# Feed-forward stage: timing of the first down-projection operand loads and of the early up-projection convolution steps

A Trainium2 kernel in Tile, reviewed for correctness before it was run.

## The reference

~~~python
import math
import jax, jax.numpy as jnp
from jax import lax
import numpy as np
D_MODEL = 1024
BATCH = 1
SEQ = 1024
DEPTH = 1
SSD_D_INNER = 1024
SSD_HEAD_DIM = 64
SSD_HEADS = SSD_D_INNER // SSD_HEAD_DIM
SSD_GROUPS = 2
SSD_D_STATE = 128
SSD_CONV = 4
SSD_CHUNK = 128
SSD_CONV_DIM = SSD_D_INNER + 2 * SSD_GROUPS * SSD_D_STATE
SSD_NORM_EPS = 1e-5
DA_HEADS = 8
DA_HEAD_DIM = 64
DA_WIDTH = DA_HEADS * 2 * DA_HEAD_DIM
ROPE_THETA = 500000.0
ROPE_DIM = DA_HEAD_DIM // 4
Q_BLOCK = 128
SUBLN_EPS = 1e-5
D_FF = 2816
FFN_CONV = 3
N_BRANCH = 2
NORM_EPS = 1e-6
IN_SPLITS = (
    SSD_D_INNER,
    SSD_D_INNER + SSD_CONV_DIM,
    SSD_D_INNER + SSD_CONV_DIM + SSD_HEADS,
    SSD_D_INNER + SSD_CONV_DIM + SSD_HEADS + DA_WIDTH,
    SSD_D_INNER + SSD_CONV_DIM + SSD_HEADS + 2 * DA_WIDTH,
    SSD_D_INNER + SSD_CONV_DIM + SSD_HEADS + 3 * DA_WIDTH,
)
IN_WIDTH = SSD_D_INNER + SSD_CONV_DIM + SSD_HEADS + 3 * DA_WIDTH + N_BRANCH * D_MODEL
kernel_name = 'hybrid_ssd_diffattn_gated_convffn'
def rms_norm(x, w, eps=NORM_EPS):
    xf = x.astype(jnp.float32)
    y = xf * lax.rsqrt(jnp.mean(xf * xf, axis=-1, keepdims=True) + eps)
    return (y * w.astype(jnp.float32)).astype(x.dtype)
def causal_dwconv(x, w, b):
    k, ch = w.shape
    y = lax.conv_general_dilated(x, w[:, None, :].astype(x.dtype), window_strides=(1,),
                                 padding=[(k - 1, 0)], dimension_numbers=('NWC', 'WIO', 'NWC'),
                                 feature_group_count=ch)
    return y + b.astype(x.dtype)
def rope_tables(seq):
    pos = jnp.arange(seq, dtype=jnp.float32)
    inv_freq = jnp.power(ROPE_THETA, -jnp.arange(0, ROPE_DIM, 2, dtype=jnp.float32) / ROPE_DIM)
    ang = pos[:, None] * inv_freq[None, :]
    return jnp.cos(ang), jnp.sin(ang)
def partial_rope(t, cos, sin):
    half = ROPE_DIM // 2
    r1 = t[..., :half].astype(jnp.float32)
    r2 = t[..., half:ROPE_DIM].astype(jnp.float32)
    cs, sn = cos[None, :, None, :], sin[None, :, None, :]
    rot = jnp.concatenate([r1 * cs - r2 * sn, r1 * sn + r2 * cs], axis=-1).astype(t.dtype)
    return jnp.concatenate([rot, t[..., ROPE_DIM:]], axis=-1)
def ssd_chunked(xs, dt, a, bm, cm):
    bsz, seq, nh, hp = xs.shape
    g, n = bm.shape[2], bm.shape[3]
    r = nh // g
    nc, l = seq // SSD_CHUNK, SSD_CHUNK
    xd = (xs.astype(jnp.float32) * dt[..., None]).reshape(bsz, nc, l, g, r, hp)
    la = (dt * a).reshape(bsz, nc, l, g, r)
    bc = bm.astype(jnp.float32).reshape(bsz, nc, l, g, n)
    cc = cm.astype(jnp.float32).reshape(bsz, nc, l, g, n)
    a_cum = jnp.cumsum(la, axis=2)
    seg = a_cum[:, :, :, None] - a_cum[:, :, None, :]
    causal = jnp.tril(jnp.ones((l, l), dtype=bool))[:, :, None, None]
    decay = jnp.exp(jnp.where(causal, seg, -jnp.inf))
    cb = jnp.einsum('bclgn,bcsgn->bclsg', cc, bc)
    y_diag = jnp.einsum('bclsgr,bcsgrp->bclgrp', cb[..., None] * decay, xd)
    decay_to_end = jnp.exp(a_cum[:, :, -1:] - a_cum)
    states = jnp.einsum('bclgn,bclgrp->bcgrpn', bc, xd * decay_to_end[..., None])
    chunk_decay = jnp.exp(a_cum[:, :, -1])
    def step(carry, inp):
        st, dec = inp
        return carry * dec[..., None, None] + st, carry
    init = jnp.zeros((bsz, g, r, hp, n), jnp.float32)
    _, prev = lax.scan(step, init, (jnp.swapaxes(states, 0, 1), jnp.swapaxes(chunk_decay, 0, 1)))
    prev = jnp.swapaxes(prev, 0, 1)
    y_off = jnp.einsum('bclgn,bcgrpn->bclgrp', cc, prev) * jnp.exp(a_cum)[..., None]
    return (y_diag + y_off).reshape(bsz, seq, nh, hp)
def ssd_branch(z, xbc, dt_raw, conv_w, conv_b, dt_bias, a_log, d_skip, norm_w):
    bsz, seq, _ = z.shape
    xbc = jax.nn.silu(causal_dwconv(xbc, conv_w, conv_b))
    xs, bm, cm = jnp.split(xbc, [SSD_D_INNER, SSD_D_INNER + SSD_GROUPS * SSD_D_STATE], axis=-1)
    xs = xs.reshape(bsz, seq, SSD_HEADS, SSD_HEAD_DIM)
    bm = bm.reshape(bsz, seq, SSD_GROUPS, SSD_D_STATE)
    cm = cm.reshape(bsz, seq, SSD_GROUPS, SSD_D_STATE)
    dt = jax.nn.softplus(dt_raw.astype(jnp.float32) + dt_bias.astype(jnp.float32))
    a = -jnp.exp(a_log.astype(jnp.float32))
    y = ssd_chunked(xs, dt, a, bm, cm)
    y = y + d_skip.astype(jnp.float32)[:, None] * xs.astype(jnp.float32)
    y = y.reshape(bsz, seq, SSD_D_INNER) * jax.nn.silu(z.astype(jnp.float32))
    yg = y.reshape(bsz, seq, SSD_GROUPS, SSD_D_INNER // SSD_GROUPS)
    yg = yg * lax.rsqrt(jnp.mean(yg * yg, axis=-1, keepdims=True) + SSD_NORM_EPS)
    return (yg.reshape(bsz, seq, SSD_D_INNER) * norm_w.astype(jnp.float32)).astype(z.dtype)
def diff_attention_branch(q, k, v, lq1, lk1, lq2, lk2, subln_w, cos, sin, lam_init):
    bsz, seq, _ = q.shape
    q = partial_rope(q.reshape(bsz, seq, 2 * DA_HEADS, DA_HEAD_DIM), cos, sin).transpose(0, 2, 1, 3)
    k = partial_rope(k.reshape(bsz, seq, 2 * DA_HEADS, DA_HEAD_DIM), cos, sin).transpose(0, 2, 1, 3)
    v = v.reshape(bsz, seq, DA_HEADS, 2 * DA_HEAD_DIM).transpose(0, 2, 1, 3)
    f32 = jnp.float32
    lam = (jnp.exp(jnp.sum(lq1.astype(f32) * lk1.astype(f32)))
           - jnp.exp(jnp.sum(lq2.astype(f32) * lk2.astype(f32))) + lam_init)
    scale = DA_HEAD_DIM ** -0.5
    outs = []
    for i in range(seq // Q_BLOCK):
        q0, q1 = i * Q_BLOCK, (i + 1) * Q_BLOCK
        s = jnp.einsum('bhqd,bhkd->bhqk', q[:, :, q0:q1], k[:, :, :q1]).astype(f32) * scale
        mask = jnp.arange(q1)[None, :] <= jnp.arange(q0, q1)[:, None]
        p = jax.nn.softmax(jnp.where(mask, s, -jnp.inf), axis=-1)
        p = p.reshape(bsz, DA_HEADS, 2, Q_BLOCK, q1)
        attn = (p[:, :, 0] - lam * p[:, :, 1]).astype(v.dtype)
        outs.append(jnp.einsum('bhqk,bhkd->bhqd', attn, v[:, :, :q1]))
    o = jnp.concatenate(outs, axis=2)
    o = rms_norm(o, subln_w, eps=SUBLN_EPS) * (1.0 - lam_init)
    return o.transpose(0, 2, 1, 3).reshape(bsz, seq, DA_WIDTH)
def setup_inputs(seed: int = 0) -> dict:
    key = jax.random.key(seed)
    ks = jax.random.split(key, 32)
    nrm = lambda k, shape, s: jax.random.normal(k, shape, jnp.float32) * s
    L = DEPTH
    dt0 = jnp.exp(jax.random.uniform(ks[7], (L, SSD_HEADS)) * (math.log(0.1) - math.log(0.001)) + math.log(0.001))
    return {
        'x': nrm(ks[0], (BATCH, SEQ, D_MODEL), 1.0),
        'c': nrm(ks[1], (BATCH, D_MODEL), 1.0),
        'w_ada': nrm(ks[2], (L, D_MODEL, 6 * D_MODEL), D_MODEL ** -0.5),
        'b_ada': nrm(ks[3], (L, 6 * D_MODEL), 0.02),
        'pre_norm1_w': 1.0 + nrm(ks[4], (L, D_MODEL), 0.05),
        'w_in': nrm(ks[5], (L, D_MODEL, IN_WIDTH), D_MODEL ** -0.5),
        'conv_ssd_w': nrm(ks[6], (L, SSD_CONV, SSD_CONV_DIM), SSD_CONV ** -0.5),
        'conv_ssd_b': nrm(ks[8], (L, SSD_CONV_DIM), 0.02),
        'dt_bias': dt0 + jnp.log(-jnp.expm1(-dt0)),
        'a_log': jnp.log(jax.random.uniform(ks[9], (L, SSD_HEADS), jnp.float32, 1.0, 16.0)),
        'd_skip': 1.0 + nrm(ks[10], (L, SSD_HEADS), 0.1),
        'ssd_norm_w': 1.0 + nrm(ks[11], (L, SSD_D_INNER), 0.05),
        'w_ssd_o': nrm(ks[12], (L, SSD_D_INNER, D_MODEL), SSD_D_INNER ** -0.5),
        'lambda_q1': nrm(ks[13], (L, DA_HEAD_DIM), 0.1),
        'lambda_k1': nrm(ks[14], (L, DA_HEAD_DIM), 0.1),
        'lambda_q2': nrm(ks[15], (L, DA_HEAD_DIM), 0.1),
        'lambda_k2': nrm(ks[16], (L, DA_HEAD_DIM), 0.1),
        'subln_w': 1.0 + nrm(ks[17], (L, 2 * DA_HEAD_DIM), 0.05),
        'w_attn_o': nrm(ks[18], (L, DA_WIDTH, D_MODEL), DA_WIDTH ** -0.5),
        'w_out': nrm(ks[19], (L, D_MODEL, D_MODEL), D_MODEL ** -0.5),
        'post_norm1_w': 1.0 + nrm(ks[20], (L, D_MODEL), 0.05),
        'pre_norm2_w': 1.0 + nrm(ks[21], (L, D_MODEL), 0.05),
        'w_up': nrm(ks[22], (L, D_MODEL, 2 * D_FF), D_MODEL ** -0.5),
        'conv_ffn_w': nrm(ks[23], (L, FFN_CONV, 2 * D_FF), FFN_CONV ** -0.5),
        'conv_ffn_b': nrm(ks[24], (L, 2 * D_FF), 0.02),
        'w_down': nrm(ks[25], (L, D_FF, D_MODEL), D_FF ** -0.5),
        'post_norm2_w': 1.0 + nrm(ks[26], (L, D_MODEL), 0.05),
    }
def reference(x, c, w_ada, b_ada, pre_norm1_w, w_in, conv_ssd_w, conv_ssd_b, dt_bias, a_log,
              d_skip, ssd_norm_w, w_ssd_o, lambda_q1, lambda_k1, lambda_q2, lambda_k2, subln_w,
              w_attn_o, w_out, post_norm1_w, pre_norm2_w, w_up, conv_ffn_w, conv_ffn_b, w_down,
              post_norm2_w):
    bsz, seq, _ = x.shape
    cos, sin = rope_tables(seq)
    for layer in range(DEPTH):
        lam_init = 0.8 - 0.6 * math.exp(-0.3 * layer)
        mod = jax.nn.silu(c) @ w_ada[layer] + b_ada[layer]
        sh1, sc1, g1, sh2, sc2, g2 = [m[:, None, :] for m in jnp.split(mod, 6, axis=-1)]
        h = rms_norm(x, pre_norm1_w[layer]) * (1.0 + sc1) + sh1
        proj = h @ w_in[layer]
        z, xbc, dt_raw, q, k, v, gates = jnp.split(proj, IN_SPLITS, axis=-1)
        y_ssd = ssd_branch(z, xbc, dt_raw, conv_ssd_w[layer], conv_ssd_b[layer], dt_bias[layer],
                           a_log[layer], d_skip[layer], ssd_norm_w[layer])
        y_att = diff_attention_branch(q, k, v, lambda_q1[layer], lambda_k1[layer], lambda_q2[layer],
                                      lambda_k2[layer], subln_w[layer], cos, sin, lam_init)
        gate_ssd, gate_att = jnp.split(jax.nn.sigmoid(gates), N_BRANCH, axis=-1)
        merged = gate_ssd * (y_ssd @ w_ssd_o[layer]) + gate_att * (y_att @ w_attn_o[layer])
        mix = merged @ w_out[layer]
        x = x + g1 * rms_norm(mix, post_norm1_w[layer])
        h2 = rms_norm(x, pre_norm2_w[layer]) * (1.0 + sc2) + sh2
        u = causal_dwconv(h2 @ w_up[layer], conv_ffn_w[layer], conv_ffn_b[layer])
        u_gate, u_val = jnp.split(u, 2, axis=-1)
        f = (jax.nn.gelu(u_gate, approximate=True) * u_val) @ w_down[layer]
        x = x + g2 * rms_norm(f, post_norm2_w[layer])
    return x
_drawn_inputs = setup_inputs
def setup_inputs(seed=0):
    import zlib
    import numpy as np
    out = dict(_drawn_inputs(seed))
    spreads = {}
    factors = {'conv_ssd_b': 7.216,
     'd_skip': 3.251,
     'lambda_q1': 5.786,
     'lambda_k1': 8.0,
     'lambda_q2': 5.696,
     'lambda_k2': 7.999,
     'subln_w': 3.504,
     'conv_ffn_b': 5.576}
    for name, (base, spread) in spreads.items():
        noise = np.random.default_rng([zlib.crc32(name.encode()), seed]).standard_normal(out[name].shape)
        drawn = base * np.exp(spread * noise) if base else spread * noise
        out[name] = __import__('jax').numpy.asarray(drawn.astype(out[name].dtype))
    for name, factor in factors.items():
        out[name] = (out[name] * factor).astype(out[name].dtype)
    return out
~~~

## The kernel before

This version passed the check below.

Parts that the change does not touch are left out, as marked.

~~~python
import math
from collections import deque
from contextlib import ExitStack
import numpy as np
import concourse.bass as bass
import concourse.tile as tile
from concourse import mybir
from concourse._compat import with_exitstack
F32 = mybir.dt.float32
F32R = mybir.dt.float32r
AF = mybir.ActivationFunctionType
ALU = mybir.AluOpType
AX = mybir.AxisListType
P = 128
D = 1024
S = 1024
HALF = 512
KD = D // P
NH = 16
NFF = 22
NSLOT = 43
LAM_INIT = 0.8 - 0.6 * math.exp(-0.3 * 0)
NEG = -1.0e30
V_B1S, V_B1C, V_PN1, V_CW, V_CB, V_SN, V_SUB, V_FW, V_FB = 0, 8, 16, 24, 72, 84, 92, 93, 225
V_BA, V_NM = 269, 301
V_DS = 333
NVEC = 341
R_DTB, R_AL, R_LAM = 0, 16, 32
NROW = 32 + 256
class Slots:
# ... lines 31 to 34 left out
    def get(self, name, dtype=F32, shape=(P, D)):
        k = self.free_list.pop(0)
        t = self.pool.tile(list(shape), dtype, tag=f"s{k}", name=name, bufs=1)
# ... lines 38 to 50 left out
def kernel_body(ctx: ExitStack, tc: tile.TileContext, a: dict, out: bass.AP, dbg=None):
    nc = tc.nc
    V, A, G, T, SP = nc.vector, nc.scalar, nc.gpsimd, nc.tensor, nc.sync
    cp = ctx.enter_context(tc.tile_pool(name="cp", bufs=1))
    wp = ctx.enter_context(tc.tile_pool(name="wp", bufs=1))
    sp = ctx.enter_context(tc.tile_pool(name="sp", bufs=1))
    pp = ctx.enter_context(tc.tile_pool(name="pp", bufs=1, space=bass.MemoryType.PSUM))
    dp = ctx.enter_context(tc.tile_pool(name="dp", bufs=1, space=bass.MemoryType.DRAM))
    SL = Slots(sp, NSLOT)
    def const(name, shape, dtype=F32):
        return cp.tile(shape, dtype, tag=name, name=name)
    pairs_of_banks = ExitStack()
    pmm = pairs_of_banks.enter_context(tc.tile_pool(name="pmm", bufs=1, space=bass.MemoryType.PSUM))
    def ps_mm(name):
        return pmm.tile([P, 2, HALF], F32, tag="mm", name=name, bufs=2)
    def ps_wa(name):
        return pp.tile([P, HALF], F32, tag="wa", name=name, bufs=2)
    def ps_wb(name):
        return pp.tile([P, HALF], F32, tag="wb", name=name, bufs=1)
    def ps_wc(name):
        return pp.tile([P, HALF], F32, tag="wc", name=name, bufs=1)
# ... lines 72 to 74 left out
    def load_block(ap, name):
        raw = wp.tile([P, KD, P], F32, tag="wraw", name=f"{name}_raw", bufs=3)
        SP.dma_start(raw.rearrange("p k c -> p (k c)"), ap)
        hi = wp.tile([P, KD, P], F32R, tag="whi", name=f"{name}_hi", bufs=4)
        lo = wp.tile([P, KD, P], F32R, tag="wlo", name=f"{name}_lo", bufs=4)
        split(hi, lo, raw)
        return hi, lo
    def load_moving(src, k0, nk, c0, w, name):
        raw = wp.tile([P, nk, w], F32, tag="wraw", name=f"{name}_raw", bufs=3)
        SP.dma_start(raw, src[k0 * P : (k0 + nk) * P, c0 : c0 + w].rearrange("(k p) c -> p k c", p=P))
        hi = wp.tile([P, nk, w], F32R, tag="whi", name=f"{name}_hi", bufs=4)
        lo = wp.tile([P, nk, w], F32R, tag="wlo", name=f"{name}_lo", bufs=4)
# ... lines 87 to 116 left out
    NADA = 8
# ... lines 118 to 122 left out
    KH = KD // 2
# ... lines 124 to 180 left out
    NF = len(firsts)
    raw0 = [wp.tile([P, KD, P], F32, tag="wraw", name=f"wf{b}_raw", bufs=3) for b in range(3)] + [raw3]
    w0 = [[wp.tile([P, KD, P], F32R, tag=f"w{n}", name=f"wf{b}_{n}", bufs=4) for n in ("hi", "lo")] for b in range(NF)]
# ... lines 184 to 201 left out
    def gate_load(j):
        gw[j] = wp.tile([P, KD, P], F32, tag="wraw", name=f"wgs{j}_raw", bufs=3)
        SP.dma_start(gw[j].rearrange("p k c -> p (k c)"), a["w_gate"][j])
    EN = mybir.EngineType
# ... lines 206 to 340 left out
    HX = {"b11": [hT[k][0] for k in range(KH)], "b21": [hT[k + KH][0] for k in range(KH)], "b22": [hT[k + KH][1] for k in range(KH)]}
# ... lines 342 to 349 left out
    zd = dp.tile([P, 8, KD, P], F32, tag="zd", name="zd")
    rsd = dp.tile([16, P], F32, tag="rsd", name="rsd")
    vd = [dp.tile([P, D], F32, tag=f"vd{i}", name=f"vd{i}") for i in range(8)]
    yd = dp.tile([P, KD, S], F32, tag="yd", name="yd")
    gsd = [dp.tile([P, S], F32, tag=f"gsd{j}", name=f"gsd{j}") for j in range(8)]
    gad = [dp.tile([P, S], F32, tag=f"gad{j}", name=f"gad{j}") for j in range(8)]
    msd = [dp.tile([P, S], F32, tag=f"msd{j}", name=f"msd{j}") for j in range(8)]
    atd = [dp.tile([P, S], F32, tag=f"atd{j}", name=f"atd{j}") for j in range(8)]
    x1d = [dp.tile([P, D], F32, tag=f"x1d{i}", name=f"x1d{i}") for i in range(8)]
    KF = NFF // 2
    gld = {n: dp.tile([P, KF, HALF], F32, tag=f"gld_{n}", name=f"gld_{n}") for n in ("a11", "a12", "a22")}
    gld |= {n: dp.tile([P, KF, 2, HALF], F32, tag=f"gld_{n}", name=f"gld_{n}") for n in ("s12", "s34")}
    wtd = {n: dp.tile([P, KF, 2, HALF], F32, tag=f"wtd_{n}", name=f"wtd_{n}") for n in ("12", "34")}
    qd = [dp.tile([P, S], F32, tag=f"qd{m}", name=f"qd{m}") for m in range(NH)]
    khd = [dp.tile([64, S], F32, tag=f"khd{m}", name=f"khd{m}") for m in range(NH)]
    kld = [dp.tile([64, S], F32, tag=f"kld{m}", name=f"kld{m}") for m in range(NH)]
    crowd = dp.tile([1, D], F32, tag="crowd", name="crowd")
    rowd = [dp.tile([1, D], F32, tag=f"rowd{i}", name=f"rowd{i}") for i in range(4)]
    xcd = dp.tile([P, 8, KD, P], F32, tag="xcd", name="xcd")
    h12d = [dp.tile([P, S], F32, tag=f"h12d{k}", name=f"h12d{k}") for k in range(KH)]
# ... lines 370 to 392 left out
    ZB = {"a11": (0, 0), "a12": (1, 0), "a21": (0, 1), "a22": (1, 1)}
    za, zw = {}, {}
    def fetch_z(n, kp, t=None):
        za[n, kp] = wp.tile([P, 2, HALF], F32, tag="wraw", name=f"wz{n}_{kp}_raw", bufs=3) if t is None else t
        r, c = ZB[n]
        SP.dma_start(za[n, kp], a["w_z"][KH * P * r + 2 * kp * P : KH * P * r + (2 * kp + 2) * P, c * HALF : (c + 1) * HALF].rearrange("(k p) c -> p k c", p=P))
    ZL = ("a11", "a12", "s2", "s1", "s3", "s4", "a22")
    def z_high(p, kp):
        zw[p, kp] = [wp.tile([P, 2, HALF], F32R, tag=f"w{n}", name=f"wz{p}_{kp}_{n}", bufs=4) for n in ("hi", "lo")]
# ... lines 402 to 409 left out
    def x_load():
# ... lines 411 to 415 left out
        t = xw[n, m] = wp.tile([P, 2, KH, P], F32, tag="wraw", name=f"xw{n}{m}", bufs=3)
# ... lines 417 to 425 left out
    def x_split(m, p):
        i = 7 * m + p
        t = xhl[m, p] = wp.tile([P, 2, KH, P], F32R, tag=("whi", "wlo")[i % 2], name=f"xw{m}_{order[p][0]}", bufs=4)
        A.activation(t[:, 0], x_left(m, p), AF.Copy)
        V.tensor_tensor(t[:, 1], x_left(m, p), t[:, 0].bitcast(F32), op=ALU.subtract)
    def x_sum(m, i):
# ... lines 432 to 434 left out
        (s2, s1), (s3, s4) = [[t[:, h] for h in range(2)] for t in sab]
        o, x_, y_, op = ((s1, a21, a22, ALU.add), (s2, s1, a11, ALU.subtract), (s3, a11, a21, ALU.subtract), (s4, a12, s2, ALU.subtract))[i]
        V.tensor_tensor(o, x_, y_, op=op)
    def x_ahead(m, p):
# ... lines 439 to 443 left out
    def x_mms(m, p):
# ... lines 445 to 447 left out
        for k in range(KH):
            wh, wl = t[:, 0, k, :], t[:, 1, k, :]
            xh_, xl_ = HX[n][k][:, 0, :], HX[n][k][:, 1, :]
            T.matmul(o, wh, xh_, start=(k == 0 and first), stop=False, skip_group_check=not first)
            T.matmul(o, wh, xl_, start=False, stop=False, skip_group_check=not first)
            T.matmul(o, wl, xh_, start=False, stop=(k == KH - 1), skip_group_check=not first)
    n_ada, n_ald, ada0 = 0, 0, 0
    ada_of = {}
# ... lines 456 to 458 left out
    def ada_load():
        nonlocal n_ald
        if n_ald < 32:
            ada_of[n_ald] = adas[(n_ald - ada0) % len(adas)]
            SP.dma_start(ada_of[n_ald], a["w_ada2"][n_ald])
            n_ald += 1
    def ada_sum(load=True, in_place=False):
        nonlocal n_ada
        r, k = divmod(n_ada, KD)
        t = ada_of.pop(n_ada)
        V.scalar_tensor_tensor(t if in_place else prod2, t, 1.0, srow2, op0=ALU.mult, op1=ALU.mult, accum_out=mcol[:, r, k : k + 1])
        n_ada += 1
# ... lines 471 to 510 left out
    acd = dp.tile([2 * 8, D], F32, tag="acd", name="acd")
    aexp = const("aexp", [P, NH])
    CH = 8 * NH
    f = lambda t: t.rearrange("p c h -> p (c h)")
    def decays_a():
        t0 = f(sp0_)
        t1 = sp1_
        x_ = f(dtc)
        V.scalar_tensor_tensor(t0, x_, -1.0, x_, op0=ALU.mult, op1=ALU.min)
        yield
        A.activation(t0, t0, AF.Exp)
# ... lines 522 to 561 left out
    with tc.manual_schedule(engines={EN.PE, EN.DVE, EN.Activation, EN.SP}):
# ... lines 563 to 570 left out
        def gate_split(j):
            hi, lo = [wp.tile([P, KD, P], F32R, tag=f"w{n}", name=f"wgs{j}_{n}", bufs=4) for n in ("hi", "lo")]
# ... lines 573 to 661 left out
        pmx = singles.enter_context(tc.tile_pool(name="pmx", bufs=1, space=bass.MemoryType.PSUM))
        def ps_x(i, name):
            return pmx.tile([P, HALF], F32, tag=f"x{i}", name=name, bufs=1)
        for m, (kind, *_) in enumerate(pairs):
# ... lines 666 to 671 left out
            for p in range(7):
# ... lines 673 to 717 left out
                else:
                    V.tensor_tensor(cg[:, HALF:], bank["Y"], ev_[:, 1, :], op=ALU.add)
                    x_sum(m + 1, 1)
                    x_ahead(m, 9)
                for st in steps_at[before].get(p, ()):
                    post(m - 1, st)
                if m == 0 and p == 2:
                    SL.put(*r21, *r22)
# ... lines 726 to 766 left out
    KSO = 4
    def down_load(t, k, i):
        r0 = (k + KF * i) * P
        SP.dma_start(t[i].rearrange("p h c -> p (h c)"), a["w_down"][r0 : r0 + P, :])
    def down_sum(t, k, n, q):
# ... lines 772 to 779 left out
    def run_bg(n):
        for _ in range(min(n, len(bg))):
            tag, f_ = bg.popleft()
            f_()
            finished.add(tag)
    def need(tag):
        while tag not in finished:
            run_bg(1)
    wv = {}
    def fetch_v(vh, kp, raw=None):
        raw = raw if raw is not None else wp.tile([P, 2, HALF], F32, tag="wraw", name=f"wv{vh}_{kp}_raw", bufs=3)
        SP.dma_start(raw, a["w_v"][2 * kp * P : (2 * kp + 2) * P, vh * HALF : (vh + 1) * HALF].rearrange("(k p) c -> p k c", p=P))
        return raw
    def split_v(vh, kp, raw, home=None):
        hi, lo = home or [wp.tile([P, 2, HALF], F32R, tag=f"w{n}", name=f"wv{vh}_{kp}_{n}", bufs=4) for n in ("hi", "lo")]
# ... lines 795 to 819 left out
    RH = NH // 2
# ... lines 821 to 838 left out
    with tc.manual_schedule(engines={EN.PE, EN.DVE, EN.Activation, EN.SP}):
# ... lines 840 to 846 left out
        def z_mms(p, q):
# ... lines 848 to 850 left out
            for k in range(KH):
                wh, wl = [t[:, k % 2, csl] for t in zw[p, k // 2]]
                xh_, xl_ = HX[n][k][:, 0, :], HX[n][k][:, 1, :]
                T.matmul(o, wh, xh_, start=(k == 0 and first), stop=False, skip_group_check=not first)
                T.matmul(o, wh, xl_, start=False, stop=False, skip_group_check=not first)
                T.matmul(o, wl, xh_, start=False, stop=(k == KH - 1), skip_group_check=not first)
        def z_sum(n, kp):
            a11, a12, a21, a22 = [za.get((x_, kp)) for x_ in ("a11", "a12", "a21", "a22")]
            if n == "s3":
                za[n, kp] = a11
                V.tensor_tensor(a11, a11, a21, op=ALU.subtract)
            elif n == "s1":
                za[n, kp] = a21
                V.tensor_tensor(a21, a21, a22, op=ALU.add)
            elif n == "s2":
                za[n, kp] = tmp
                V.tensor_tensor(tmp, a22, a11, op=ALU.subtract)
# ... lines 868 to 877 left out
        for p in range(7):
            if p in (1, 3):
                zY = z_banks(p)
            for n, q in enumerate((3, 0, 1, 2) if p == 6 else range(4)):
                z_mms(p, q)
                if p == 0:
                    if n < 2:
                        split_z(1, n)
                    for st in (2 * n, 2 * n + 1):
                        post(last_pair, st)
                    if n == 1:
                        ada_row(0)
# ... lines 890 to 895 left out
                elif p == 1:
                    A.copy(e_of(e0, q), zX[q])
                    if n < 2:
                        z_sum("s2", n)
                        z_high(2, n)
                        z_sum("s1", n)
                        z_low(2, n)
                        z_sum("s4", n)
# ... lines 904 to 907 left out
                elif p == 2:
# ... lines 909 to 914 left out
                    if q == 3:
                        SL.put(*HX["t2"], za["s1", 0], za["s1", 1])
                        e1 = [SL.get(f"ze1{i}", F32, (P, 2, HALF)) for i in range(2)]
                        srow2, adas, ada0 = SL.get("srow2"), [SL.get(f"adas{i}") for i in range(3)], n_ada
# ... lines 919 to 988 left out
    pmm = pairs_of_banks.enter_context(tc.tile_pool(name="pmm2", bufs=1, space=bass.MemoryType.PSUM))
    BT, CT = [xbcT[8], xbcT[9]], [xbcT[10], xbcT[11]]
    vev = SL.get("vev", F32, (P, 2, HALF))
    GW = HALF
# ... lines 993 to 1004 left out
    def v_stream():
        for vh in range(2):
            for i in range(8):
# ... lines 1008 to 1010 left out
                for k in range(KD):
# ... lines 1012 to 1017 left out
                    if k % 2 == 0 and ((vh == 0 and i == 7 and k > 0) or (vh == 1 and i == 0 and k < 4)):
                        if v_low:
                            v_low.pop()()
                            if k == 4 and vh == 0:
                                v_raw.append(fetch_v(1, 3))
                        if v_raw:
                            v_low.append(split_v(1, (k // 2 - 1) % 4, v_raw.pop(0)))
                    if k < KD - 1:
                        yield
# ... lines 1027 to 1121 left out
    def fetch_seq(n):
        if n < len(seq):
            kind, b = seq[n]
            seq_w[n] = wp.tile([P, KD, P], F32, tag="wraw", name=f"{kind}{b}_raw", bufs=3)
# ... lines 1126 to 1202 left out
    def split_seq(n):
        if n < len(seq) - 1:
            raw = seq_w[n]
            seq_w[n] = [wp.tile([P, KD, P], F32R, tag=f"w{x_}", name=f"{seq[n][0]}{seq[n][1]}_{x_}", bufs=4) for x_ in ("hi", "lo")]
            split(*seq_w[n], raw)
    def rope(kind, b, ps, ks=()):
# ... lines 1209 to 1214 left out
        V.tensor_tensor(qf, qf, sw, op=ALU.add)
        if ks is not None:
            rope_parts(ks)
    def rope_parts(ks):
# ... lines 1219 to 1224 left out
    with tc.manual_schedule(engines={EN.PE, EN.DVE, EN.Activation, EN.SP}):
        split_seq(0)
        old = None
        for n in range(4):
# ... lines 1229 to 1231 left out
            for half in range(2):
                block_half(ps[:, half, :], seq_w[n], hT, half)
                if half == 0:
                    split_seq(n + 1)
                    if n > 0:
                        fetch_seq(n + 3)
                    if old is not None:
                        rope(*old, turns_in_rope.get(n, ()))
                if (n, half) == (0, 1):
# ... lines 1241 to 1243 left out
                for k in turns.get((n, half), ()):
                    split_y(k, min(n, 1))
                    if n == 0 and k % 2 == 1:
                        load_y(1, k // 2)
# ... lines 1248 to 1258 left out
                elif (n, half) == (3, 0):
                    SL.put(*yr)
                    rsr = [SL.get(f"rsr{g}") for g in range(2)]
                    for g in range(2):
                        SP.dma_start(rsr[g], rsd[8 * g : 8 * g + 8].rearrange("c t -> (c t)")[None].broadcast_to([P, S]))
                if half == 0 and old is not None:
                    store_qk(*old[:2], hi, lo)
            if n == 0:
# ... lines 1267 to 1341 left out
    def fetch(n):
        if n < len(blocks):
            kind, j = blocks[n]
            raws[n] = wp.tile([P, KD, P], F32, tag="wraw", name=f"{kind}{j}_raw", bufs=3)
            SP.dma_start(raws[n].rearrange("p k c -> p (k c)"), a["w_gate"][8 + j] if kind == "ga" else a[kind][j])
    def split_later(n):
        if n >= len(blocks):
            return
        kind, j = blocks[n]
        raw = raws.pop(n)
        hi = wp.tile([P, KD, P], F32R, tag="whi", name=f"{kind}{j}_hi", bufs=4)
        lo = wp.tile([P, KD, P], F32R, tag="wlo", name=f"{kind}{j}_lo", bufs=4)
# ... lines 1354 to 1366 left out
    def dense_stream():
        splits[0], raws[1] = seq_w[12], seq_w[13]
        finished.add(("w", 0))
        for n, (kind, j) in enumerate(blocks):
            fetch(n + 2)
            need(("w", n))
            split_later(n + 1)
            w = splits.pop(n)
            for half in range(2):
                ps = ps_wa(f"{kind}p{j}_{half}")
# ... lines 1377 to 1411 left out
    def scores(t, behind=None):
# ... lines 1413 to 1418 left out
        def mms(sc, s):
            for n0 in range(0, L, HALF):
                n1 = min(L, n0 + HALF)
                T.matmul(sc[:, n0:n1], qs_[s][:, tsl], ks_[s][:, n0:n1], start=True, stop=False)
                T.matmul(sc[:, n0:n1], qs_[s][:, tsl], kl[s][:, n0:n1], start=False, stop=True)
        if L <= HALF:
            sc = ps_mm(f"sc{j}_{i}")
            for s in range(2):
                mms(sc[:, s, :], s)
            if behind is not None:
                behind()
            V.tensor_tensor(sc[:, :, dsl], sc[:, :, dsl], maskneg[:, None, :].broadcast_to([P, 2, P]), op=ALU.add)
# ... lines 1431 to 1439 left out
        else:
            scs = [sc.rearrange("p h t -> p (h t)")[:, :L] for sc in scs]
            for s in range(2):
                mms(scs[s], s)
        if behind is not None:
            behind()
        for s in range(2):
# ... lines 1447 to 1467 left out
    def transposes(t, k0):
        j, i = items[t]
        nk = min(4, i + 1 - k0)
        ptr = ps_wb(f"at{j}_{i}_{k0}")
        at = aTs[0][:, (k0 // 4 + i) % 2]
        for k in range(nk):
            T.transpose(ptr[:, k * P : (k + 1) * P], pt_[i % 2][0][:, (k0 + k) * P : (k0 + k + 1) * P], ident)
        A.copy(at[:, :nk].rearrange("p k q -> p (k q)"), ptr[:, : nk * P])
        return at, nk
    po_of = {}
    def values(t, k0, at, nk):
        j, i = items[t]
        grp, qi = divmod(i, 4)
        if qi == 0 and k0 == 0:
            po_of[j, grp] = ps_wc(f"o{j}_{grp}").rearrange("p (q d) -> p q d", d=P)
        for k in range(nk):
            kt = k0 + k
            T.matmul(po_of[j, grp][:, qi, :], at[:, k, :], vt[j % 2][:, kt, :], start=(kt == 0), stop=(kt == i))
# ... lines 1486 to 1517 left out
    def att_in():
        nonlocal n_in
        if n_in < len(parts):
            k, half = parts[n_in]
            SP.dma_start(stg[n_in // 2 % 2][:, n_in % 2, :], atd[k][:, half * HALF : (half + 1) * HALF])
            n_in += 1
    def att_split():
        nonlocal n_att
        if n_att < len(parts):
            k, half = parts[n_att]
            st = stg[n_att // 2 % 2][:, n_att % 2, :]
            oT[k][half] = new_hl(f"oT{k}_{half}")
            split(oT[k][half][:, 0, :], oT[k][half][:, 1, :], st)
            n_att += 1
            att_in()
    raw_ao, w_ao = {}, {}
    def fetch_ao(j):
        if j < KD:
            raw_ao[j] = wp.tile([P, KD, P], F32, tag="wraw", name=f"wao{j}_raw", bufs=3)
            SP.dma_start(raw_ao[j].rearrange("p k c -> p (k c)"), a["w_attn_o"][j])
    def split_ao(j):
        if j < KD:
            hi, lo = w_ao[j] = [wp.tile([P, KD, P], F32R, tag=f"w{n}", name=f"wao{j}_{n}", bufs=4) for n in ("hi", "lo")]
            split(hi, lo, raw_ao.pop(j))
    NFIRST, NLAST = 20, 20
    nfill = sum(2 * KD for _ in blocks) - NFIRST - NLAST
# ... lines 1544 to 1546 left out
    with tc.manual_schedule(engines={EN.PE, EN.DVE, EN.Activation, EN.Pool}):
# ... lines 1548 to 1554 left out
        def finish_item():
            if held:
                item = held.pop()
                values(*item)
                emitted["values"] += 1
# ... lines 1560 to 1562 left out
        def finish_group():
            nonlocal pend
            if done_group:
                pend = done_group.pop()
                norm_o(*pend)
        for t, (j, i) in enumerate(items):
# ... lines 1569 to 1591 left out
            else:
                held.append((t, 0, *x[0]))
            turn_out = i % 4 == 2 and pend is not None
            early = 2 if turn_out and j == 7 else 0
            fill(early)
# ... lines 1597 to 1601 left out
            if turn_out:
                pend = None
            if not nxt:
                finish_item()
                finish_group()
# ... lines 1607 to 1643 left out
        wo = [[None] * 4 for _ in range(2)]
        fbs = [h * KF + k for k in range(KF) for h in range(2)]
        wsd = [[dp.tile([P, 2, HALF], F32, tag=f"wsd{m}_{i}", name=f"wsd{m}_{i}") for i in range(2)] for m in range(3)]
        def early_load(m):
# ... lines 1648 to 1673 left out
        for j in range(KD):
            w = w_ao.pop(j)
            ps = ps_mm(f"ao{j}")
            SP.dma_start(gth, gad[j])
# ... lines 1678 to 1723 left out
    pm = ctx.enter_context(tc.tile_pool(name="pm", bufs=1, space=bass.MemoryType.PSUM))
    def ps_m(i, name):
        return pm.tile([P, HALF], F32, tag=f"m{i}", name=name, bufs=1)
    HB = {n: [None] * KH for n in ("b11", "b21", "t2", "t1", "t3", "b22", "t4")}
    order = (("b11", "X"), ("b21", "Z"), ("t2", "X"), ("t1", "Y"), ("t3", "X"), ("b22", "Y"), ("t4", "X"))
    NPAIR = len(fbs)
# ... lines 1730 to 1734 left out
    def w_load(n=1):
        nonlocal n_load
        for _ in range(n):
            if n_load == len(loads):
# ... lines 1739 to 1741 left out
            t = wt[kind, m] = wp.tile([P, 2, KH, P], F32, tag="wraw", name=f"wu{kind}{m}", bufs=3)
# ... lines 1743 to 1760 left out
    def w_high(m, p):
        nonlocal n_hl
        i = n_hl % 10
        n_hl += 1
        name = f"wu{m}_{order[p][0]}"
        if i < 2:
            t = sp.tile([P, 2, KH, P], F32R, tag=f"s{SL.of[id(hls[i])][0]}", name=name, bufs=1)
        else:
            t = wp.tile([P, 2, KH, P], F32R, tag=("whi", "wlo")[i % 2], name=name, bufs=4)
# ... lines 1770 to 1777 left out
    def w_sum(m, i):
        if m >= NPAIR:
            return
        (a11, a12), (a21, a22) = [[wt[n, m][:, h] for h in range(2)] for n in "fv"]
        (s2, s1), (s3, s4) = [[t[:, h] for h in range(2)] for t in sab]
        o, x_, y_, op = ((s1, a21, a22, ALU.add), (s2, s1, a11, ALU.subtract), (s3, a11, a21, ALU.subtract), (s4, a12, s2, ALU.subtract))[i]
        V.tensor_tensor(o, x_, y_, op=op)
    def up_mms(m, p, ks=range(KH), end=KH - 1):
# ... lines 1786 to 1788 left out
        for k in ks:
            wh, wl = t[:, 0, k, :], t[:, 1, k, :]
            xh_, xl_ = HB[n][k][:, 0, :], HB[n][k][:, 1, :]
            T.matmul(out_, wh, xh_, start=(k == 0 and first), stop=False, skip_group_check=not first)
            T.matmul(out_, wh, xl_, start=False, stop=False, skip_group_check=not first)
            T.matmul(out_, wl, xh_, start=False, stop=(k == end), skip_group_check=not first)
    def up_banks(m, x_, z_):
        banks[m] = {"X": ps_m(x_, f"upx{m}"), "Z": ps_m(z_, f"upz{m}")}
    def up_conv(m, step):
# ... lines 1798 to 1810 left out
        V.tensor_tensor(g_, g_, uv, op=ALU.mult)
        k = fb % KF
        if fb < KF:
            SP.dma_start(gld["a11"][:, k, :], g_[:, :HALF])
        else:
            SP.dma_start(gld["a12"][:, k, :], g_[:, :HALF])
            SP.dma_start(gld["a22"][:, k, :], g_[:, HALF:])
    def up_gsum(m, i):
        k = fbs[m] % KF
        (l11, l21), (l12, l22) = [(t[:, :HALF], t[:, HALF:]) for t in ug]
        s1, s2, s3, s4 = gsum[0][:, 0, :], gsum[0][:, 1, :], gsum[1][:, 0, :], gsum[1][:, 1, :]
        o, x_, y_, op = ((s1, l21, l22, ALU.add), (s2, s1, l11, ALU.subtract), (s3, l11, l21, ALU.subtract), (s4, l12, s2, ALU.subtract))[i]
        V.tensor_tensor(o, x_, y_, op=op)
        if i % 2:
            SP.dma_start(gld[("s12", "s34")[i // 2]][:, k, :, :], gsum[i // 2])
    xr = [SL.get(f"xr{i}") for i in range(4)]
    tms = [SL.get(f"tm{i}") for i in range(2)]
# ... lines 1828 to 1831 left out
    wdr = [[SL.get(f"wdm{k}{i}", F32, (P, 2, HALF)) for i in range(2)] for k in range(3)]
    dn_todo = [(k, n) for k in range(KSO, KF) for n in range(4)]
    def dn_step(count):
        for _ in range(min(count, len(dn_todo))):
            k, n = dn_todo.pop(0)
            t = wdr[k % 3]
            down_sum(t, k, n, G)
            if n > 1 and k + 3 < KF:
                down_load(t, k + 3, n - 2)
            elif n == 3:
# ... lines 1842 to 1912 left out
    with tc.manual_schedule(engines={EN.PE, EN.DVE, EN.Activation, EN.Pool}):
        k0, k1 = range(KH), range(KH, KD)
        units = list(range(KD))
        for i in range(8):
            if i == 0:
# ... lines 1918 to 1928 left out
                dn_step(8)
                continue
            if i == 1:
                mix_mms(1, 0, k0)
# ... lines 1933 to 1935 left out
                mix_square(1, 0)
                continue
            if i == 4:
                xr += [SL.get(f"xr{q + 4}") for q in range(4)]
            load_res(i)
            for n, (ch, ks) in enumerate(((0, k0), (0, k1), (1, k0), (1, k1))):
                mix_mms(i, ch, ks)
                if n == 0:
                    lows = [first_half(units.pop(0))] if i == 5 else []
                    mix_end(i - 1)
                    if i == 5:
# ... lines 1947 to 1959 left out
                if i == 4 and n == 3:
                    first = first_half(units.pop(0))
                if units and (i == 6 or (i == 5 and n > 0)):
                    first_half(units.pop(0))()
                if i == 6 and n == 2:
                    SL.put(*xr[:4])
# ... lines 1966 to 2068 left out
        for p in range(2):
            w_split(2, p)
        up_banks(2, 1, 3)
        up_mms(2, 0)
        up_mms(2, 1)
        for m in range(2):
            w_high(m, 6)
        for k in range(KH):
            V.tensor_tensor(part(hb2, k), part(hb2, k), part(tbs, k), op=ALU.subtract)
        SL.put(*c22, *hb1, *tbs)
        for k in range(KH):
            HB["t4"][k] = new_hl(f"t4_{k}")
        for k in range(KH):
            high("t4", k, hb2)
        A.copy(ev_of(2, 0), banks[2]["X"])
        for m in range(2):
            w_low(m, 6)
        w_load(2)
        for k in range(KH):
            low("t4", k, hb2)
        for m in range(2):
            up_mms(m, 6)
        for m in range(2):
            V.tensor_tensor(cgv[m][0][:, HALF:], banks[m]["Y"], ev_of(m, 1), op=ALU.add)
        SL.put(*hb2)
        w_split(2, 2)
        for m in range(2):
            A.copy(cgv[m][1][:, :HALF], banks[m]["X"])
        w_split(2, 3)
        w_load()
        w_split(2, 4)
        sab = [SL.get(f"sab{i}", F32, (P, 2, KH, P)) for i in range(2)]
        ug = [SL.get(f"ug{i}") for i in range(2)]
        uv = SL.get("uv")
        gsum = [SL.get(f"gsum{i}", F32, (P, 2, HALF)) for i in range(2)]
        KP = (KF + 1) // 2
        gop = [[None] * KP for _ in range(2)]
        downs = (("a11", "b11", "X"), ("a12", "b21", "Y"), ("s2", "t2", "X"), ("s1", "t1", "Y"), ("s3", "t3", "X"), ("s4", "b22", "Y"), ("a22", "t4", "X"))
        n_st = 0
        def left_part(p, kp):
            nonlocal n_st
            if p >= len(downs):
                return
            nk = min(2, KF - 2 * kp)
            st = gst[n_st % 2]
            n_st += 1
            if gop[p % 2][kp] is None:
                gop[p % 2][kp] = [SL.get(f"g{p % 2}_{kp}_{n}", F32R, (P, 2, HALF)) for n in ("hi", "lo")]
            hi, lo = gop[p % 2][kp]
            n = downs[p][0]
            src = gld[n] if n[0] == "a" else gld["s12" if n in ("s1", "s2") else "s34"][:, :, 1 - int(n[1]) % 2, :]
            SP.dma_start(st[:, :nk], src[:, 2 * kp : 2 * kp + nk, :])
            split(hi[:, :nk], lo[:, :nk], st[:, :nk])
        def right_part(p, kp):
            n = downs[p][1]
            nk = min(2, KF - 2 * kp)
            if n[0] == "b":
                r, c = int(n[1]) - 1, int(n[2]) - 1
                return load_moving(a["w_down"], r * KF + 2 * kp, nk, c * HALF, HALF, f"wd{n}_{kp}")
            raw = wp.tile([P, 2, HALF], F32, tag="wraw", name=f"wd{n}_{kp}_raw", bufs=3)
            i = int(n[1]) - 1
            SP.dma_start(raw[:, :nk], wtd[("12", "34")[i // 2]][:, 2 * kp : 2 * kp + nk, i % 2, :])
            hi = wp.tile([P, 2, HALF], F32R, tag="whi", name=f"wd{n}_{kp}_hi", bufs=4)
            lo = wp.tile([P, 2, HALF], F32R, tag="wlo", name=f"wd{n}_{kp}_lo", bufs=4)
            split(hi[:, :nk], lo[:, :nk], raw[:, :nk])
            return hi, lo
        def down_mms(p, kp, q):
            rn, bk = downs[p][1:]
            more = rn in ("t2", "t3", "t4", "b22")
            o = dbank[bk][q]
            tsl = slice(q * P, (q + 1) * P)
            gh, gl = gop[p % 2][kp]
            for kk in range(min(2, KF - 2 * kp)):
                k = 2 * kp + kk
                wh, wl = wd[kp][0][:, kk, :], wd[kp][1][:, kk, :]
                T.matmul(o, gh[:, kk, tsl], wh, start=(k == 0 and not more), stop=False, skip_group_check=more)
                T.matmul(o, gh[:, kk, tsl], wl, start=False, stop=False, skip_group_check=more)
                T.matmul(o, gl[:, kk, tsl], wh, start=False, stop=(k == KF - 1), skip_group_check=more)
        wd = {}
        def w_ahead(m, p):
            m, p = m + p // 7, p % 7
            if m < NPAIR:
                w_split(m, p)
                if m == 2:
                    w_load(p in (5, 6))
                else:
                    w_load(p in (4, 6))
        convs = {(m, p): [(up_conv, m - 1, p)] for m in range(8, NPAIR) for p in range(5)}
        for m in range(8, NPAIR, 2):
            for i in range(4):
                convs.setdefault((m + (i == 3), (4 + i) % 7), []).append((up_gsum, m - 1, i))
        early = [(up_conv, 0, i) for i in range(2, 5)] + [(up_conv, 1, i) for i in range(4)]
        early = [[x_] for x_ in early] + [[(up_conv, 1, 4)], [(up_gsum, 1, 0), (up_gsum, 1, 1)], [(up_gsum, 1, 2), (up_gsum, 1, 3)], []]
# ... lines 2162 to 2167 left out
        for n, x_ in enumerate(early):
            convs[2 + (n + 3) // 7, (n + 3) % 7] = x_
        for m in range(2, NPAIR):
            cg, cv = cgv[m % 2]
            if m > 2:
                up_banks(m, *((0, 2) if m % 2 else (1, 3)))
            bank = banks[m]
            for p in range(2 if m == 2 else 0, 7):
                if p == 3:
                    bank["Y"] = ps_wa(f"upy{m}")
                up_mms(m, p)
                todo = convs.get((m, p), [])
                if p == 0:
                    w_sum(m, 3)
                    w_ahead(m, 3)
                    A.copy(cgv[(m - 1) % 2][1][:, :HALF], banks[m - 1]["X"])
                elif p == 1:
                    A.copy(ev_of(m, 0), bank["X"])
                    if m > 2:
                        w_sum(m, 2)
                        w_ahead(m, 4)
                elif p == 2:
                    if m == 2:
                        up_conv(0, 0)
                        up_conv(0, 1)
                    V.tensor_tensor(cg[:, :HALF], bank["Z"], ev_of(m, 0), op=ALU.add)
                    w_ahead(m, 5)
                elif p == 3:
                    A.copy(ev_of(m, 1), bank["X"])
                    w_ahead(m, 6)
                elif p == 4:
                    A.copy(ev_of(m, 0), bank["Y"])
                    w_ahead(m, 7)
                elif p == 5:
                    V.tensor_tensor(cv[:, HALF:], bank["X"], ev_of(m, 0), op=ALU.add)
                    w_sum(m + 1, 0)
                    w_ahead(m, 8)
                else:
                    V.tensor_tensor(cg[:, HALF:], bank["Y"], ev_of(m, 1), op=ALU.add)
                    w_sum(m + 1, 1)
                    w_ahead(m, 9)
                for f_, *x_ in todo:
                    f_(*x_)
                if m == NPAIR - 1:
                    SL.put(*HB[order[p][0]])
                    if p == 3:
                        SL.put(*sab)
                        gst = [SL.get_last(f"gst{i}", F32, (P, 2, HALF)) for i in range(2)]
                    if p in (4, 6):
                        left_part(0, p // 2 - 2)
                    elif p == 5:
                        wd[0] = right_part(0, 0)
        SL.put(*hls)
        dbank = {"X": [ps_wa("dx0"), ps_wa("dx1"), ps_wb("dx2"), ps_wc("dx3")], "Y": [ps_m(i, f"dy{i}") for i in range(4)]}
        m = NPAIR - 1
        A.copy(cgv[m % 2][1][:, :HALF], banks[m]["X"])
        rest = [[(up_conv, m, i)] for i in range(4)] + [[(up_conv, m, 4), (up_gsum, m, 0)], [(up_gsum, m, i) for i in range(1, 4)]]
        for kp in range(KP):
            for q in range(4):
                down_mms(0, kp, q)
                if q == 0 and kp + 1 < KP:
                    wd[kp + 1] = right_part(0, kp + 1)
                elif q == 1 and kp + 2 < KP:
                    left_part(0, kp + 2)
                elif q == 2:
                    if kp < KP - 1:
                        left_part(1, kp)
                    for f_, *x_ in rest[kp]:
                        f_(*x_)
        left_part(1, KP - 1)
    es = [SL.get(f"es{i}", F32, (P, 2, HALF)) for i in range(4)]
    SL.put(*cgv[0], *cgv[1], *evs, *ug, uv, *gsum)
    g2r = SL.get("g2r")
    fo = [SL.get(f"fo{i}") for i in range(8)]
    x1r = [SL.get(f"x1r{i}") for i in range(4)]
    ssf = const("ssf", [P, 8, 2])
    rsf = const("rsf", [P, 8])
    SP.dma_start(g2r, rowd[3].broadcast_to([P, D]))
    def finish(i, ch, src, junk):
        csl = slice(ch * HALF, (ch + 1) * HALF)
        o = fo[i][:, csl]
        A.activation(junk, src, AF.Square, scale=1.0 / 32, accum_out=ssf[:, i, ch : ch + 1])
        if i < 4 or ch == 1:
            V.tensor_tensor(o, src, g2r[:, csl], op=ALU.mult)
    def write_out(i, src=None):
        r_ = rsf[:, i : i + 1]
        V.scalar_tensor_tensor(r_, ssf[:, i, 0:1], 1e-6, ssf[:, i, 1:2], op0=ALU.add, op1=ALU.add)
        G.tensor_tensor(r_, r_, nhalf[:, 0:1], op=ALU.pow)
        if src is None:
            V.scalar_tensor_tensor(fo[i], fo[i], r_, x1r[i % 4], op0=ALU.mult, op1=ALU.add)
            SP.dma_start(out[i * P : (i + 1) * P, :], fo[i])
            return
# ... lines 2260 to 2265 left out
    ahead = None
    for p, (ln, rn, bk) in enumerate(downs):
        bank = dbank[bk]
        last = p == len(downs) - 1
        if p > 0:
            wd = {} if ahead is None else {0: ahead}
# ... lines 2272 to 2274 left out
            for kp, q in sched:
                if kp not in wd:
                    wd[kp] = right_part(p, kp)
                if kp not in left_done:
                    left_done.add(kp)
                    if kp == KP - 2 and not last:
                        ahead = right_part(p + 1, 0)
                    left_part(p + 1, kp)
                down_mms(p, kp, q)
        for q in range(4):
# ... lines 2285 to 2303 left out
def host_arrays(i):
# ... lines 2305 to 2325 left out
    ropc = np.tile(np.concatenate([cs, cs]), (8, 1))
    rops = np.tile(np.concatenate([-sn, sn]), (8, 1))
# ... lines 2328 to 2353 left out
def kernel(**inputs):
# ... lines 2355 to 2358 left out
    aps = {n[3:]: nc.dram_tensor(n, v.shape, mybir.dt.from_np(v.dtype), kind="ExternalInput").ap() for n, v in arrays.items()}
    out = nc.dram_tensor("out_0_dram", (1024, 1024), F32, kind="ExternalOutput").ap()
# ... lines 2361 to 2365 left out
~~~

## The change

The change separates the DMA half of `left_part` into `left_load`. The first two left operands of the down projection are now requested at steps 3 and 4 of the last up-projection pair and split at steps 5 and 6, so the splits find their data already on chip. It also relieves step 4 of pair 2: the convolution work listed there joins the front of step 5's list. The arithmetic is meant to stay the same, with only the issue order moving.

~~~diff
--- before.py
+++ after.py
@@ -2104,21 +2104,26 @@
         KP = (KF + 1) // 2
         gop = [[None] * KP for _ in range(2)]
         downs = (("a11", "b11", "X"), ("a12", "b21", "Y"), ("s2", "t2", "X"), ("s1", "t1", "Y"), ("s3", "t3", "X"), ("s4", "b22", "Y"), ("a22", "t4", "X"))
         n_st = 0
+        asked = {}
+        def left_load(p, kp):
+            nonlocal n_st
+            st = asked[p, kp] = gst[n_st % 2]
+            n_st += 1
+            n, nk = downs[p][0], min(2, KF - 2 * kp)
+            src = gld[n] if n[0] == "a" else gld["s12" if n in ("s1", "s2") else "s34"][:, :, 1 - int(n[1]) % 2, :]
+            SP.dma_start(st[:, :nk], src[:, 2 * kp : 2 * kp + nk, :])
         def left_part(p, kp):
-            nonlocal n_st
             if p >= len(downs):
                 return
             nk = min(2, KF - 2 * kp)
-            st = gst[n_st % 2]
-            n_st += 1
+            if (p, kp) not in asked:
+                left_load(p, kp)
+            st = asked.pop((p, kp))
             if gop[p % 2][kp] is None:
                 gop[p % 2][kp] = [SL.get(f"g{p % 2}_{kp}_{n}", F32R, (P, 2, HALF)) for n in ("hi", "lo")]
             hi, lo = gop[p % 2][kp]
-            n = downs[p][0]
-            src = gld[n] if n[0] == "a" else gld["s12" if n in ("s1", "s2") else "s34"][:, :, 1 - int(n[1]) % 2, :]
-            SP.dma_start(st[:, :nk], src[:, 2 * kp : 2 * kp + nk, :])
             split(hi[:, :nk], lo[:, :nk], st[:, :nk])
         def right_part(p, kp):
             n = downs[p][1]
             nk = min(2, KF - 2 * kp)
@@ -2205,19 +2210,25 @@
                 else:
                     V.tensor_tensor(cg[:, HALF:], bank["Y"], ev_of(m, 1), op=ALU.add)
                     w_sum(m + 1, 1)
                     w_ahead(m, 9)
+                if m == 2 and p == 4:
+                    convs[m, 5] = todo + convs.get((m, 5), [])
+                    continue
                 for f_, *x_ in todo:
                     f_(*x_)
                 if m == NPAIR - 1:
                     SL.put(*HB[order[p][0]])
                     if p == 3:
                         SL.put(*sab)
                         gst = [SL.get_last(f"gst{i}", F32, (P, 2, HALF)) for i in range(2)]
-                    if p in (4, 6):
-                        left_part(0, p // 2 - 2)
+                    if p in (3, 4):
+                        left_load(0, p - 3)
                     elif p == 5:
+                        left_part(0, 0)
                         wd[0] = right_part(0, 0)
+                    elif p == 6:
+                        left_part(0, 1)
         SL.put(*hls)
         dbank = {"X": [ps_wa("dx0"), ps_wa("dx1"), ps_wb("dx2"), ps_wc("dx3")], "Y": [ps_m(i, f"dy{i}") for i in range(4)]}
         m = NPAIR - 1
         A.copy(cgv[m % 2][1][:, :HALF], banks[m]["X"])
~~~

## The check

The check is the build for the chip, then a run in the instruction-level simulator with its race detector on. The run must end, and the outputs must be finite and agree with the reference within bounds. The ways it can end:

A. it passes
B. a data race: two accesses to the same memory (SBUF, PSUM or DRAM) that nothing orders, a PSUM bank conflict among them
C. a semaphore race: a wait that different increments can meet, or an increment or clear that is not ordered with a wait and can change what the wait sees
D. deadlock or hang: instructions wait on each other for ever, whether the build finds the cycle, the simulator stops, or the run times out
E. NaN or inf turns up in an output or on the way
F. wrong values: finite, but they differ from the reference by more than the check allows
G. a read of memory that was never written or still holds another tile's data, or an access out of bounds
H. the build refuses the kernel: no space, an operand or instruction that the hardware rules do not allow, or a check of the builder such as low-precision accumulation
I. the chip stops the program with an error

## The review, before the run

**Left loads.** `gst` is created at `p == 3` of the last pair, ahead of `left_load(0, p - 3)` in the same trip, so the name is bound.
- Staging: (0,0) takes `gst[0]` and (0,1) takes `gst[1]`. They are split at p = 5 and p = 6. The next load, `left_part(0, 2)`, returns to `gst[0]` after its split is emitted. Two buffers suffice.
- Bookkeeping: `asked` is filled twice and popped twice. Every other call with `p < len(downs)` loads and pops at once. `n_st` advances once per load, in the old order.
- DRAM source: `gld["a11"]` columns 0 to 3 come from pairs 0, 2, 4 and 6, whose step 4 was emitted long before pair 21. The tracked dependency orders the store before the load.
- Slot reuse: at p = 3 `gst` takes freed slots, probably those of `sab`. The last read of `sab` should be the split of s4, emitted by `w_ahead(m, 5)` at p = 2. The DMA waits for the release.
- Slots for `g0_0_*`: they are popped from the front of the free list one trip later, after more slots were returned. Nothing shown takes slots in between, so space is no tighter.

**PSUM.** Banks, `start`/`stop` flags and matmul order are unchanged. Apart from the `todo` loop, whose work is deferred, the `continue` at (2, 4) skips only the last-pair block, which does not apply to m = 2.

**The moved convolution work.** `early[n]` goes to position n + 3, counted from pair 2:
- (2, 3): `up_conv(0, 2)`
- (2, 4): `up_conv(0, 3)`
- (2, 5): `up_conv(0, 4)`

After the change (2, 5) runs `up_conv(0, 3)` and then `up_conv(0, 4)`. Their mutual order is right.

What matters is what else happens at (2, 5). Pair 2 uses `cgv[2 % 2]`, the same two tiles as pair 0. At p = 5 the branch body, which precedes the `todo` loop, does

`V.tensor_tensor(cv[:, HALF:], bank["X"], ev_of(m, 0), op=ALU.add)`

This overwrites tokens 512 to 1023 of pair 0's value projection.

The body of `up_conv` is mostly not shown, but the old placement reveals what its steps read:
- `up_conv(0, 0)` and `up_conv(0, 1)` are forced at p = 2, just before `cg[:, :HALF]` is overwritten. Steps 0 and 1 therefore read the gate tile.
- Step 4 multiplies `g_` by `uv` and stores. In the old passing code it already ran after the `cv` write, so it does not need `cv`.
- That leaves steps 2 and 3 for the three-tap convolution of `cv` into `uv`. Formerly they sat at p = 3 and p = 4, the last two places before the overwrite.

Step 3 now falls behind the write. DVE and Activation run in code order in this block. Dependency tracking follows emission order, so it orders the step 3 read after the pair 2 write. Nothing races and nothing is uninitialised: `uv` simply gets one or more taps from feature block 1 (`fbs[2]`) instead of block 0.

**Size.** One block of 22 is affected, for half of the tokens. If one of three similar taps is replaced by independent data, the squared error of that block is about 2/3 of its own power. Over all features that is sqrt(0.67/22), about 17% of `f` on those rows. RMS normalisation does not remove it, and `g2` carries it into the output. A kernel with hi/lo-split operands should be far inside any bound that tolerates this.

**Other pairs.** Pair 1 reaches step 3 at (3, 2), before its `cv` write at (3, 5). The steady state finishes step 3 a whole pair earlier. Only pair 0 is exposed.

**Least trust:** the deferral `convs[m, 5] = todo + convs.get((m, 5), [])`. It would be harmless only if step 3 does not read `cv[:, HALF:]`, or if the omitted lines rearrange `early`.

Chances: A 21%, B 2%, C 1%, D 2%, E 1%, F 70%, G 1%, H 1%, I 1%.

Forecast: F.

## The result

The version gave wrong values.

~~~text
output 0 (1, 1024, 1024): relative error 6.489e-02 (under 2e-2 is asked for); farthest at (0, 875, 148): 0.3321687579154968 for 2.5272016525268555
~~~

## The repair

A later version passed the same check. Against the failing version:

~~~diff
--- before.py
+++ after.py
@@ -2205,21 +2205,18 @@
                     w_ahead(m, 7)
                 elif p == 5:
                     V.tensor_tensor(cv[:, HALF:], bank["X"], ev_of(m, 0), op=ALU.add)
                     w_sum(m + 1, 0)
                     w_ahead(m, 8)
                 else:
                     V.tensor_tensor(cg[:, HALF:], bank["Y"], ev_of(m, 1), op=ALU.add)
                     w_sum(m + 1, 1)
                     w_ahead(m, 9)
-                if m == 2 and p == 4:
-                    convs[m, 5] = todo + convs.get((m, 5), [])
-                    continue
                 for f_, *x_ in todo:
                     f_(*x_)
                 if m == NPAIR - 1:
                     SL.put(*HB[order[p][0]])
                     if p == 3:
                         SL.put(*sab)
                         gst = [SL.get_last(f"gst{i}", F32, (P, 2, HALF)) for i in range(2)]
                     if p in (3, 4):
                         left_load(0, p - 3)
~~~

## Why

**The fault.** These lines cause it:

`if m == 2 and p == 4:`
`convs[m, 5] = todo + convs.get((m, 5), [])`
`continue`

They take the convolution work listed for step 4 of pair 2 and put it at the front of step 5's list. The `continue` has no other effect there, because the block it skips is guarded by `if m == NPAIR - 1:`.

**Which work moves.** The assignment `convs[2 + (n + 3) // 7, (n + 3) % 7] = x_` places the printed `early` entries as follows:
- n = 0 goes to (2, 3) and holds `(up_conv, 0, 2)`.
- n = 1 goes to (2, 4) and holds `(up_conv, 0, 3)`.
- n = 2 goes to (2, 5) and holds `(up_conv, 0, 4)`.

So `up_conv(0, 3)`, a step of pair 0, moves from (2, 4) to (2, 5).

**What it moves past.** The branch body runs before `for f_, *x_ in todo:`. At p = 5 that body starts with

`V.tensor_tensor(cv[:, HALF:], bank["X"], ev_of(m, 0), op=ALU.add)`

Here `cg, cv = cgv[m % 2]`, and 2 % 2 = 0, so this `cv` is pair 0's value tile. Between the old place and the new one the code also issues `up_mms(2, 5)`, `w_sum(3, 0)` and `w_ahead(2, 8)`. Those produce PSUM sums and weight operands for pairs 2 and 3. Of everything written in between, `cv[:, HALF:]` is the one printed place that holds pair 0's convolution input.

After the change, step 3 reads that half once it already holds pair 2's projection, feature block 1 instead of block 0. Step 4 multiplies the result into the gate. The wrong half of the product then goes through `up_gsum` into the sums; `gld["a11"]` takes only `g_[:, :HALF]`, tokens that the causal taps compute without the overwritten half.

**How the message follows.** Emission order puts the read cleanly after the write, so there is no race. The bytes are written and finite, so the only symptom is values.

The tool's farthest element is token 875. That lies in the half 512 to 1023 that `cv[:, HALF:]` covers.

The size also fits. Replacing one of three similar taps in one of 22 blocks costs about sqrt((2/3)/22) = 17% of `f` on half the tokens, or about 12% over all of them. Estimated from the input spreads in the reference, the `f` term is somewhat under half of the output's magnitude, so a total error of several per cent is expected. The tool reports 6.489e-02.

**The repair.** It deletes the three lines and changes nothing else. `up_conv(0, 3)` is again issued at (2, 4), ahead of the overwrite. This cures the fault: the step reads its own pair's data again.

The rest of the change has nothing to do with the failure. The repaired version still has `left_load`, the `asked` dictionary, the loads at p = 3 and 4 of the last pair and the splits at p = 5 and 6, and it passed.

**Not settled.** Most of `up_conv` is left out, as are the lines just after `early` is built. That step 3 reads `cv[:, HALF:]` is inferred from the order and from the repair. How many taps were spoiled is not shown, and the size arithmetic is too rough to tell one tap from two.

## On a chip

Yes, a chip would return the same kind of wrong values with no error, because the overwrite of `cv[:, HALF:]` is issued before the step that still needs the old contents. This rests on the code's order; no chip run is shown.

## The review in hindsight

The review chose F and named the deferral as the place deserving least trust, which the repair confirms. The deciding step was to ask what else happens at (2, 5): "Pair 2 uses `cgv[2 % 2]`, the same two tiles as pair 0", together with the fact that the branch body runs before the `todo` loop.

It made up for the omitted body of `up_conv` by reading the old placement. Steps 0 and 1 were forced in ahead of the `cg` overwrite, and step 4 already ran after the `cv` write. That left steps 2 and 3 as the readers of `cv`.

It also cleared the `left_load` half with slot and counter arithmetic, and the passing run with that half intact bears this out.

One sentence is firmer than its support: "`uv` simply gets one or more taps from feature block 1" is written as fact, although it was an inference about lines that are left out. The review's list of what would make the deferral harmless does state that condition.

## What to carry to other kernels

When work is deferred by one step in a software pipeline, list every write issued between the old place and the new one, and check each against the tiles the moved work reads. With tiles chosen by `m % 2`, work left over from pair m - 2 shares its tiles with pair m, so it has to be issued before pair m's first write to the bytes it still reads. Dependency tracking keeps the order it is given, so a read moved behind a tracked overwrite raises no race; here it showed only as wrong values.
